# A change to a kernel

A Trainium2 kernel in Tile for eight cores. Each change is traced through the code before it is run; then its result is given, and at the end why.

## The inputs

From the reference program:

~~~python
D_MODEL = 1024
BATCH = 1
SEQ = 512
DEPTH = 2
HEAD_DIM = 64
GRID_W = 64
Q_BLOCK = 128
EPS = 1e-6
NEG_BIG = -1e30
F_MIN = 1e-6
A_HEADS = 6
A_KV_HEADS = 2
ROPE_THETA = 10000.0
B_HEADS = 4
B_KEY_DIM = 64
B_CHUNK = 64
C_HEADS = 6
C_KV_HEADS = 2
C_BRANCHES = ((128, 1), (512, 4), (2048, 16))
D_FF = 2816
CONV_W = 3
A_W = A_HEADS * HEAD_DIM
B_W = B_HEADS * HEAD_DIM
B_K = B_HEADS * B_KEY_DIM
C_W = C_HEADS * HEAD_DIM
MIX_W = A_W + B_W + C_W
SPLITS = (A_W, A_KV_HEADS * HEAD_DIM, A_KV_HEADS * HEAD_DIM,
          B_K, B_K, B_K, B_W, B_W,
          C_W, C_KV_HEADS * HEAD_DIM, C_KV_HEADS * HEAD_DIM)
IN_W = sum(SPLITS)
kernel_name = "hybrid_parallel_rope_hgrn2_dilated_encoder"
_drawn_inputs = setup_float32
def setup_float32(seed: int = 0) -> dict:
    key = jax.random.key(0)
    ks = jax.random.split(key, 20)
    nrm = lambda k, shape, s: jax.random.normal(k, shape, jnp.float32) * s
    return {
        "x": nrm(ks[0], (BATCH, SEQ, D_MODEL), 1.0),
        "c": nrm(ks[1], (BATCH, D_MODEL), 1.0),
        "w_ada": nrm(ks[2], (DEPTH, D_MODEL, 6 * D_MODEL), D_MODEL ** -0.5),
        "b_ada": nrm(ks[3], (DEPTH, 6 * D_MODEL), 0.01),
        "norm_g": 1.0 + nrm(ks[4], (DEPTH, 2, D_MODEL), 0.01),
        "w_in": nrm(ks[5], (DEPTH, D_MODEL, IN_W), D_MODEL ** -0.5),
        "a_q_norm": 1.0 + nrm(ks[6], (DEPTH, HEAD_DIM), 0.01),
        "a_k_norm": 1.0 + nrm(ks[7], (DEPTH, HEAD_DIM), 0.01),
        "b_lb": nrm(ks[8], (2, DEPTH, B_K), 0.5),
        "b_out_norm": 1.0 + nrm(ks[9], (DEPTH, HEAD_DIM), 0.01),
        "c_q_norm": 1.0 + nrm(ks[10], (DEPTH, HEAD_DIM), 0.01),
        "c_k_norm": 1.0 + nrm(ks[11], (DEPTH, HEAD_DIM), 0.01),
        "w_out": nrm(ks[12], (DEPTH, MIX_W, D_MODEL), MIX_W ** -0.5),
        "w_up": nrm(ks[13], (DEPTH, D_MODEL, 2 * D_FF), D_MODEL ** -0.5),
        "conv_w": nrm(ks[14], (DEPTH, CONV_W, 2 * D_FF), CONV_W ** -0.5),
        "conv_b": nrm(ks[15], (DEPTH, 2 * D_FF), 0.01),
        "w_down": nrm(ks[16], (DEPTH, D_FF, D_MODEL), D_FF ** -0.5),
    }
def setup_float32(seed=0):
    import zlib
    import numpy as np
    out = dict(_drawn_inputs(seed))
    spreads = {}
    factors = {'norm_g': 4.774,
     'a_q_norm': 8.0,
     'a_k_norm': 8.0,
     'b_out_norm': 8.0,
     'c_q_norm': 8.0,
     'c_k_norm': 8.0,
     'conv_b': 7.222}
    for name, (base, spread) in spreads.items():
        noise = np.random.default_rng([zlib.crc32(name.encode()), seed]).standard_normal(out[name].shape)
        drawn = base * np.exp(spread * noise) if base else spread * noise
        out[name] = __import__('jax').numpy.asarray(drawn.astype(out[name].dtype))
    for name, factor in factors.items():
        out[name] = (out[name] * factor).astype(out[name].dtype)
    return out
def setup_inputs():
    return {k: jnp.asarray(v).astype(jnp.bfloat16) for k, v in setup_float32(0).items()}
~~~

## The kernel

This version passes the check below. Parts that the changes do not touch are left out, as marked.

~~~python
# ... lines 1 to 6 stand in the diff
BF = mybir.dt.bfloat16
F32 = mybir.dt.float32
F16 = mybir.dt.float16
U8 = mybir.dt.uint8
ALL = [list(range(8))]
EPS = 1e-6
NEG = -1e30
FLOOR = float(np.log(1e-6) - np.log1p(-1e-6))
STRIP = 640
NSC = 9
def input_shard_spec():
    return {
        "w_ada": (None, None, ("core_a", "core_b", "hbm")),
        "b_ada": (None, ("core_a", "core_b", "hbm")),
    }
def _core_tables():
    inv = 10000.0 ** (-np.arange(0, 32, 2, dtype=np.float64) / 32)
    t = np.arange(512)
    def tab(ts):
        ar = (ts // 64)[:, None] * inv
        ac = (ts % 64)[:, None] * inv
        c = np.concatenate([np.cos(ar), np.cos(ar), np.cos(ac), np.cos(ac)], 1)
        s = np.concatenate([-np.sin(ar), np.sin(ar), -np.sin(ac), np.sin(ac)], 1)
        return c, s
    slopes = 2.0 ** (-8.0 * np.arange(1, 7) / 6)
    rope = np.zeros((8, 128, 2, 6, 64))
    strip = np.zeros((8, 128, 3, STRIP))
    sca = np.zeros((8, 128, NSC))
    for r in range(8):
        g, h = r // 2, r % 2
        tiles = [t[128 * k:128 * k + 128] for k in range(4)]
        tiles += [256 * h + 128 * j + np.arange(128) for j in range(2)]
        for b, ts in enumerate(tiles):
            if g < 2:
                c, s = tab(ts)
                rope[r, :, 0, b], rope[r, :, 1, b] = c, s
            else:
                rope[r, :, 0, b] = 1.0
        if g >= 2:
            d = np.abs(256 * h + np.arange(128)[:, None] - np.arange(STRIP)[None] + 128)
            cnt = (d <= 64) * 1.0 + ((d <= 256) & (d % 4 == 0)) + ((d <= 1024) & (d % 16 == 0))
            lc = np.where(cnt > 0, np.log(np.maximum(cnt, 1.0)), NEG)
            for e in range(3):
                strip[r, :, e] = np.maximum(lc - slopes[3 * (g - 2) + e] * d, NEG)
        sca[r, :, 0:7] = np.array([1.0 if g < 2 else 0.0, 0.0 if g < 2 else 1.0, 1.0 - h, float(h),
                                   -float(h), 1.0 - 2 * h, 2.0 * h - 1])[None]
        low = np.arange(128) < 64
        sca[r, :, 7] = np.where(low, -1.0, 1.0)
        sca[r, :, 8] = low
    per = np.concatenate([sca, rope.reshape(8, 128, 768)], 2)
    return per.astype(np.float32), strip.reshape(8, 128, 3 * STRIP).astype(np.float32)
def _masks():
    i = np.arange(128)
    s, t = i[:, None] % 64, np.arange(64)[None, :]
    out = np.zeros((2, 128, 4, 64), np.uint8)
    side = np.zeros((2, 128, 3, 256), np.float16)
    u = np.arange(256)
    for h in range(2):
        out[h, :, 0] = (s // 8 == t // 8) & ((s <= t) if h == 0 else (s >= t))
        for n, m in enumerate((8, 16, 32)):
            same = s // (2 * m) == t // (2 * m)
            sl, tl = s % (2 * m) < m, t % (2 * m) < m
            out[h, :, n + 1] = same & ((sl & ~tl) if h == 0 else (~sl & tl))
        for n, m in enumerate((64, 128)):
            side[h, :, n] = (u % (2 * m) < m) == (h == 0)
        side[h, :, 2] = ((i < 64) == (h == 0))[:, None]
    return out.reshape(2, 128, 256), side.reshape(2, 128, 768)
class _Tile:
    def __init__(self, make, prev, name):
        self.make, self.prev, self.name, self.t, self.acc = make, prev, name, None, []
    def __getitem__(self, k):
        if self.t is None:
            self.t = self.make()
        return self.t[k]
class _Op:
    __slots__ = ("engs", "cost", "fn", "deps", "succ", "dma", "cp", "left", "ready", "end", "inst", "n", "lat", "prio")
class _Plan:
    def __init__(self):
        self.ops, self.tags = [], {}
    def tile(self, pool, shape, dt, name, tag=None, n=1, **kw):
# ... lines 87 to 92 left out
        hist.append(t)
        return t
    def add(self, engs, cost, fn, r=(), w=(), after=(), dma=0.0, lat=0.0, prio=0.0):
        o = _Op()
        o.engs = engs if isinstance(engs, tuple) else (engs,)
        o.cost = cost if isinstance(cost, tuple) else (cost,) * len(o.engs)
        o.fn, o.dma, o.lat, o.n, o.succ, o.inst, o.prio = fn, dma, lat, len(self.ops), [], None, prio
        deps = set(a for a in after if a is not None)
        for keys, wr in ((r, False), (w, True)):
            for key in keys:
                t, sub = key if isinstance(key, tuple) else (key, None)
                for p, psub, pw in t.acc:
                    if (wr or pw) and (sub is None or psub is None or sub == psub):
                        deps.add(p)
                if t.prev is not None:
                    deps.update(p for p, _, _ in t.prev.acc)
        for keys, wr in ((r, False), (w, True)):
            for key in keys:
                t, sub = key if isinstance(key, tuple) else (key, None)
                t.acc.append((o, sub, wr))
        deps.discard(o)
        o.deps = list(deps)
        for d in deps:
            d.succ.append(o)
        self.ops.append(o)
        return o
    def run(self):
# ... lines 120 to 128 left out
        while avail:
# ... lines 130 to 153 left out
            for s in o.succ:
                s.left -= 1
                s.ready = max(s.ready, o.end + (0.13 if s.engs == (e,) else 0.2))
                if not s.left:
                    avail.append(s)
            order.append((st, len(order), o, e))
# ... lines 160 to 165 left out
def kernel(tc, ins, outs):
    nc = tc.nc
    out = outs[0]
    pid = nc.partition_id()
    g, h, mx, kv = pid // 2, pid % 2, pid // 4, (pid // 2) % 2
# ... lines 171 to 179 left out
    V, S, G, T = nc.vector, nc.scalar, nc.gpsimd, nc.tensor
    ET = mybir.EngineType
    P = _Plan()
    DA = ("DVE", "ACT")
    with tc.sbuf_pool(name="sb", bufs=1) as sb, tc.psum_pool(name="ps", bufs=1) as pp, \
            tc.tile_pool(name="dr", bufs=1, space=bass.MemoryType.DRAM) as dp:
        def st(shape, dt, name, tag=None, n=1):
            return P.tile(sb, shape, dt, name, tag, n)
        def bank(tag, shape, dt=F32, n=1):
# ... lines 189 to 192 left out
            class _View:
                def __getitem__(self, k):
                    v = t[:, 0:size]
                    if pat:
                        v = v.rearrange(pat, **dict(zip("bc", shape[2:])))
# ... lines 198 to 209 left out
        def copy(e, o, i):
            return V.tensor_copy(o, i) if e == "DVE" else S.activation(o, i, AF.Copy)
# ... lines 212 to 215 left out
        def warm(n, after, rhs=None, key=None, into=None):
            pz = into or ps("S", [128, 512])
# ... lines 218 to 221 left out
            return P.add("PE", 0.23 * n, go, r=[idh, key or side], w=[pz.key], after=after)
        def load(dst, src, w, dma, r=(), after=(), eng="SP", dyn=False, gate=(), chain=False, prio=0.0):
            if chain:
                queued = dma
                if window[0] > 50:
                    after = tuple(after) + tuple(bulk[-1:])
                for b_ in reversed(bulk):
                    if queued >= window[0]:
                        gate = tuple(gate) + (b_,)
                        break
                    queued += b_.dma
            def go(e):
                i = (nc.sync if e == "SP" else nc.scalar).dma_start(out=dst(), in_=src())
                for gt in gate:
                    if gt is not None:
                        tc.add_manual_dep(i.ins, gt.inst.ins.name,
                                          mybir.DependencyInfo(mybir.DependencyClass.Sync, mybir.DependencyReason.DATA),
                                          reason="load window")
                return i
            o = P.add(eng, 0.5 if dyn else 0.4, go, r=r, w=w, after=tuple(after) + tuple(gate) , dma=dma, prio=prio)
            if chain:
                bulk.append(o)
            return o
        def coll(sends, shared, r, w, dma, lat=0.0):
            def go(e):
                gr, sh = sends(), shared()
                with tc.collective(replica_groups=ALL, shared_outs=[t for ts in sh for t in ts], sems=len(gr)) as cc:
                    incs = []
                    for sem, bc in zip(cc.sems, gr):
                        inc = 0
                        for o, i, kw in bc:
                            inc += cc.remote_dma_broadcast_einops(o, i, remote_sem=sem, **kw)
                        incs.append(inc)
                    for sem, inc, ts in zip(cc.sems, incs, sh):
                        z = cc.wait_inc(sem, inc, acquire=ts)
                    return z
            return P.add("POOL", 0.1, go, r=r, w=w, dma=dma, lat=lat)
# ... lines 259 to 261 left out
        rank = iter(range(1000000, 0, -1000))
        early = lambda *a, **k: load(*a, prio=float(next(rank)), **k)
        wada, win, wout, wup, wdn = [None] * 2, [None] * 2, [None] * 2, [None] * 2, [None] * 2
        def load_ada(l, ks=range(4), gate=(), chain=False, ld=load, eng="SP"):
            if wada[l] is None:
                wada[l] = st([128, 8, 768], BF, f"wada{l}", "big")
            w = wada[l]
            for k in ks:
                ld(lambda k=k: w[:, 2 * k:2 * k + 2, :],
                   lambda k=k: ins["w_ada"][l].rearrange("(p a) n -> p a n", a=8)[:, 2 * k:2 * k + 2, :],
                   [(w, k)], 1.2, gate=gate, chain=chain, eng=eng)
        cT = st([128, 8], BF, "cT")
        early(lambda: cT[:], lambda: ins["c"][0, :].rearrange("(p a) -> p a", a=8), [cT], 0.06, eng="ACT")
        two = st([128, 2, 128], F32, "two")
        early(lambda: two[:].rearrange("p a b -> p (a b)"), lambda: two_d[:, :], [two], 0.36, eng="ACT")
        c2 = lambda: two[:, 0, :]
        idf = lambda: two[:, 1, :]
        xb = st([128, 512], BF, "xb")
        for s in range(2):
            early(lambda s=s: xb[64 * s:64 * s + 64, :],
                  lambda s=s: ins["x"][0].rearrange("(hh r) c -> hh r c", hh=2)[:, bass.ds(pid * 32, 32), 512 * s:512 * s + 512],
                  [(xb, s)], 0.2, dyn=True)
        vr = st([44, 128], BF, "vr")
        vs = st([4, 128], BF, "vs")
        P.add("DVE", 0.1, lambda e: V.memset(vs[:], 0.0), w=[vs], prio=2e6)
        early(lambda: vr[0:32, :], lambda: ins["norm_g"][:, :, :].rearrange("l i (a n) -> (l i a) n", n=128), [(vr, 1)], 0.05, eng="SP")
        early(lambda: vr[32:44, :], lambda: ins["b_ada"][:, :].rearrange("l (j n) -> (l j) n", n=128), [(vr, 2)], 0.05, eng="SP")
        load_ada(0, (0,), ld=early, eng="ACT")
        load_ada(0, (1, 2, 3), ld=early)
        per = st([128, NSC + 768], F32, "per")
        early(lambda: per[:], lambda: per_d[bass.ds(pid, 1), :, :].rearrange("o p n -> p (o n)"), [per], 1.2, dyn=True)
        gains = st([128, 2, 4, 64], BF, "gains")
        for n, k in enumerate(("a_q_norm", "a_k_norm", "c_q_norm", "c_k_norm")):
# ... lines 295 to 302 left out
        def load_win(l, gates, chain=False, js=(1, 2, 3, 4, 5, 0, 6), load=load):
            if win[l] is None:
                win[l] = st([128, 8, 640], BF, f"win{l}", "win")
            w = win[l]
            wr = ins["w_in"][l].rearrange("(a p) n -> p a n", p=128)
            for j in js:
                o, n, src, key = WIN[j]
                load(lambda o=o, n=n: w[:, :, o:o + n], lambda n=n, src=src: wr[:, :, bass.ds(src(), n)],
# ... lines 311 to 314 left out
        o64 = st([128, 128], BF, "o64")
        idh = st([128, 128], F16, "idh")
        idb = st([128, 128], BF, "idb")
# ... lines 318 to 331 left out
        P.add("DVE", 0.15, lambda e: V.tensor_copy(idh[:], idf()), r=[two], w=[idh])
        P.add("DVE", 0.15, lambda e: V.tensor_copy(idb[:], idf()), r=[two], w=[idb])
        X = st([128, 512], F32, "X")
        P.add("DVE", 0.3, lambda e: V.tensor_copy(X[:], xb[:]), r=[xb], w=[X])
        def rms_send(Gs, SH, gk, after=(), src=None):
            src = src or X
# ... lines 338 to 340 left out
            for c in range(2):
                cc = slice(256 * c, 256 * c + 256)
                P.add("ACT", 0.4, lambda e, c=c, cc=cc: S.activation(sq_[:], src[:, cc], AF.Square, accum_out=ss[:, 3 * c:3 * c + 1]),
                      r=[(src, c)], w=[sq_, (ss, 3 * c)], after=after)
# ... lines 345 to 349 left out
            pmo = P.add("PE", 0.4, pm_, r=[two, (ss, 0), (ss, 3)], w=[pm.key])
            P.add("ACT", 0.2, lambda e: S.activation(ss[:, 1:2], pm[:], AF.Ln, bias=eps[:, 0:1]), r=[pm.key, eps], w=[(ss, 1)])
            P.add("ACT", 0.2, lambda e: S.activation(ss[:, 2:3], ss[:, 1:2], AF.Exp, scale=-0.5), r=[(ss, 1)], w=[(ss, 2)])
            P.add("DVE", 0.25, lambda e: V.tensor_scalar(xn[:, 0:256], src[:, 0:256], ss[:, 2:3], None, op0=A.mult), r=[(src, 0), (ss, 2)], w=[(xn, 0)])
            P.add("ACT", 0.4, lambda e: S.activation(xn[:, 256:512], src[:, 256:512], AF.Copy, scale=ss[:, 2:3]), r=[(src, 1), (ss, 2)], w=[(xn, 1)])
            hs = st([128, 8, 2, 32], F16, "hs", n=2)
            for q in range(2):
# ... lines 357 to 360 left out
                tro = P.add("PE", 0.25, tr, r=[(xn, q), idh], w=[pt.key])
                eng = ("DVE", "ACT")[q]
                for s in range(2):
                    if Gs is None:
                        P.add(eng, 0.3, lambda e, s=s, q=q, pt=pt: copy(
                            e, hs[:, 4 * s + 2 * q:4 * s + 2 * q + 2].rearrange("p a h f -> p a (h f)"),
                            pt[:, :, 64 * s:64 * s + 64]), r=[pt.key], w=[(hs, (s, q))])
                    else:
                        for j in range(2):
# ... lines 370 to 376 left out
                            P.add(eng, 0.25, ev, r=[pt.key] + gk, w=[(hs, a)])
# ... lines 378 to 381 left out
        def gather(hs, name):
            hT = st([128, 8, 512], F16, name)
            def sends():
                hv = hT[:].rearrange("p a (h r f) -> p a h r f", h=2, r=8)
                return [[(hv[:, 4 * s:4 * s + 4, hh], hs[:, 4 * s:4 * s + 4, hh, :], dict(repeat="R p a f -> S p a R f"))
                         for hh in range(2)] for s in range(2)]
            o = tuple(p for p, _, w_ in hs.acc if w_)
            coll(sends, lambda: [[hT[:, 4 * s:4 * s + 4, :]] for s in range(2)], [hs], [hT], 2.9)
            return hT, o
        def first_exchange(hs, m0, mg):
            hT = st([128, 8, 512], F16, "hTa")
            def sends():
                hv = hT[:].rearrange("p a (h r f) -> p a h r f", h=2, r=8)
                x = [[(hv[:, :, hh], hs[:, :, hh, :], dict(repeat="R p a f -> S p a R f"))] for hh in range(2)]
                return [x[0], ada_send(m0, mg), x[1]]
            coll(sends, lambda: [[hT[:, :, 0:256]], [mg[:]], [hT[:, :, 256:512]]], [hs, m0], [hT, mg], 3.0)
# ... lines 398 to 403 left out
        hs0 = rms_send(None, None, [], src=xb)
        hs_done = P.ops[-1]
        vT = st([128, 48], F32, "vT")
        for k, (src, n, keys) in enumerate(((vr, 44, [(vr, 1), (vr, 2)]), (vs, 4, [vs]))):
            pv = ps("B", [128, 128], BF)
            P.add("PE", 0.2, lambda e, pv=pv, src=src, n=n: T.transpose(pv[:, 0:n], src[:], idb[0:n, 0:n]), r=keys + [idb], w=[pv.key])
            P.add("DVE", 0.2, lambda e, pv=pv, n=n, k=k: V.tensor_copy(vT[:, 44 * k:44 * k + n], pv[:, 0:n]), r=[pv.key], w=[(vT, k)])
# ... lines 411 to 427 left out
        def ada(l, after=()):
            pa = ps("OT"[l], [128, 6, 2])
            for k in range(4):
                def mm(e, k=k):
                    for a in (2 * k, 2 * k + 1):
                        for j in range(6):
                            i = T.matmul(pa[:, j, :], lhsT=wada[l][:, a, 128 * j:128 * j + 128], rhs=c16[:, a, :],
                                         start=(a == 0 and j == 0), stop=(a == 7 and j == 5))
                    return i
                P.add("PE", 0.65, mm, r=[(wada[l], k), c16], w=[pa.key], after=after)
# ... lines 438 to 440 left out
            def m_(e):
                V.tensor_tensor(m0[:, 0], pa[:, :, 0], vT[:, 32 + 6 * l:38 + 6 * l], op=A.add)
                return V.tensor_tensor(m0[:, 1], pa[:, :, 1], m0[:, 0], op=A.add)
            mo = P.add("DVE", 0.35, m_, r=[pa.key, (vT, 0)], w=[m0])
            return m0, mg, gs, mo
        def ada_send(m0, mg):
            return [(mg[:], m0[:, 1], dict(repeat="R p c -> S p R c"))]
# ... lines 448 to 450 left out
                P.add("DVE", 0.15, lambda e, i=i: V.scalar_tensor_tensor(
                    gs[:, i, :], m(8 + 24 * i, 16 + 24 * i), 1.0, vT[:, (2 * l + i) * 8:(2 * l + i) * 8 + 8],
                    op0=A.add, op1=A.mult), r=[mg, (vT, 0)], w=[(gs, i)])
            return m, gs, mg, mo
        def gate_rows(l, md):
# ... lines 456 to 460 left out
            P.add("PE", 0.3, lambda e: T.transpose(pg[0:48, :], m(0, 48), idf()), r=[mg, two], w=[pg.key])
            P.add("DVE", 0.2, lambda e: V.tensor_copy(mr[:], pg[0:48, :]), r=[pg.key], w=[mr])
            load(lambda: dr[:], lambda: mr[:], [drk], 0.1, r=[mr], after=bulk[-1:])
            gr = st([128, 2, 512], F16, f"gr{l}", "gr")
            for i in range(2):
                load(lambda i=i: gr[:, i, :],
# ... lines 467 to 476 left out
        load(lambda: masks[:].rearrange("p a b -> p (a b)"), lambda: mask_d[bass.ds(h, 1), :, :].rearrange("o p n -> p (o n)"),
             [masks], 0.1, dyn=True, gate=(hs_done,), after=(P.ops[-1],))
        side = st([128, 3, 256], F16, "side")
        load(lambda: side[:].rearrange("p a b -> p (a b)"), lambda: side_d[bass.ds(h, 1), :, :].rearrange("o p n -> p (o n)"),
             [side], 0.6, dyn=True, gate=(hs_done,), after=(P.ops[-1],))
        strip = st([128, 3, STRIP], F32, "strip")
        for e_ in range(3):
            load(lambda e_=e_: strip[:, e_, :], lambda e_=e_: strip_d[bass.ds(pid, 1), :, STRIP * e_:STRIP * e_ + STRIP].rearrange("o p n -> p (o n)"),
                 [(strip, e_)], 1.0, dyn=True, gate=(hs_done,), after=(P.ops[-1],), chain=True)
        cvr = st([16, 384], BF, "cvr")
        P.add("DVE", 0.1, lambda e: V.memset(cvr[:], 0.0), w=[cvr])
        for l in range(2):
            load(lambda l=l: cvr[6 * l:6 * l + 6, 0:352],
                 lambda l=l: ins["conv_w"][l].rearrange("k (b n) -> (k b) n", b=2)[:, bass.ds(pid * 352, 352)],
                 [(cvr, l)], 0.05, dyn=True, gate=(hs_done,), after=bulk[-1:])
        load(lambda: cvr[12:16, 0:352], lambda: ins["conv_b"][:, :].rearrange("l (b n) -> (l b) n", b=2)[:, bass.ds(pid * 352, 352)],
             [(cvr, 2)], 0.05, dyn=True, gate=(hs_done,), after=bulk[-1:])
# ... lines 494 to 503 left out
        def lower_bounds(after):
            P.add("DVE", 0.25, lb_a, r=[vT], w=[lbt], after=after)
            lbo.append(P.add("ACT", 0.2, lambda e: S.activation(lbt[:, 3:4], lbt[:, 2:3], AF.Exp), w=[lbt]))
# ... lines 507 to 517 left out
        def rope_gain(l, eng, after=()):
            E = {"DVE": V, "POOL": G}[eng]
            CG[l] = st([128, 10, 64], F32, f"CG{l}", "CG")
            SG[l] = st([128, 10, 64], F32, f"SG{l}", "SG")
            for qk in range(2):
# ... lines 523 to 535 left out
                P.add(eng, 0.5 if eng == "DVE" else 0.9, cg, r=[per, gq], w=[(CG[l], qk)], after=() if qk else after)
# ... lines 537 to 549 left out
                P.add(eng, 0.9 if eng == "DVE" else 2.0, sg, r=[per, gq], w=[(SG[l], qk)], after=() if qk else after)
        cvT = st([128, 3, 16], F32, "cvT")
        def conv_vectors():
            pc = ps("T", [128, 3, 16], BF)
# ... lines 554 to 557 left out
            P.add("PE", 0.3, pc_, r=[cvr, idb], w=[pc.key])
            P.add("DVE", 0.2, lambda e: V.tensor_copy(cvT[:], pc[:]), r=[pc.key], w=[cvT])
        def load_wout(l, gates):
            wout[l] = t = st([128, 8, 1024], BF, f"wout{l}", "big")
            w = ins["w_out"][l]
            res = []
            for i, r0 in ((0, 0), (2, 640)):
                v = w[r0:r0 + 384, :].rearrange("(g q) n -> q g n", g=2)
                res.append(load(lambda i=i: t[:, i:i + 2, :], lambda v=v: v[0:128], [(t, i)], 1.6, gate=gates, chain=True))
                res.append(load(lambda i=i: t[0:64, 4 + i:6 + i, :], lambda v=v: v[128:192], [(t, 4 + i)], 0.8, gate=gates, chain=True))
            res.append(load(lambda: t[64:128, 4:8, :], lambda: w[384:640, :].rearrange("(g q) n -> q g n", g=4), [(t, 9)], 1.6, gate=gates, chain=True))
            return res
        def load_wup(l, gates):
            wup[l] = t = st([128, 8, 704], BF, f"wup{l}", "wup")
            w = ins["w_up"][l].rearrange("(a p) n -> p a n", p=128)
            return [load(lambda b=b: t[:, :, 352 * b:352 * b + 352], lambda b=b: w[:, :, bass.ds(pid * 352 + 2816 * b, 352)],
                         [(t, b)], 2.2, dyn=True, gate=gates, chain=True) for b in range(2)]
        def load_wdn(l, pieces, gates):
            if wdn[l] is None:
                wdn[l] = st([128, 3, 8, 1024], BF, f"wdn{l}", "wdn")
# ... lines 578 to 580 left out
            for j in pieces:
                m, k = j // 4, j % 4
                n = 128 if m < 2 else 96
                res.append(load(lambda m=m, n=n, k=k: t[0:n, m, 2 * k:2 * k + 2, :],
# ... lines 585 to 589 left out
        def mixer(l, hT):
# ... lines 591 to 601 left out
            first = P.add("PE", 1.3, halves(pf, 448), r=[hT] + wkeys(l, 0), w=[pf.key])
            pk = [ps("S", [128, 2, 192]) for _ in range(2)]
            pqa = ps("O", [128, 2, 192])
            for tt in range(4):
# ... lines 606 to 610 left out
                P.add("PE", 0.9, rows, r=[hT] + wkeys(l, 1), w=[(pk[tt // 2].key, tt % 2)])
            for j in range(2):
# ... lines 613 to 617 left out
                P.add("PE", 0.9, rowq, r=[hT] + wkeys(l, 2), w=[(pqa.key, j)])
            P.add("PE", 1.3, halves(pq, 512), r=[hT] + wkeys(l, 4), w=[pq.key])
# ... lines 620 to 633 left out
                P.add("DVE", 0.2, lambda e: V.tensor_scalar(fm[:], xm[:], lbt[:, 1:2], lbt[:, 2:3], op0=A.mult, op1=A.max), r=[xm, lbt], w=[fm])
# ... lines 635 to 637 left out
            P.add(DA, (0.34, 0.3), lambda e: copy(e, q16[:], pq[:]), r=[pq.key], w=[q16])
            b = st([128, 256], F32, "bcum")
            P.add("DVE", 0.6, lambda e: V.tensor_tensor_scan(b[:], ones[:, 0:1].to_broadcast([128, 256]), lf[:], 0.0, op0=A.mult,
                                                             op1=A.subtract if l == 0 else A.add), r=[lf, ones], w=[b])
            Xs = st([128, 256], F32, "Xs")
            P.add("DVE", 0.4, lambda e: V.scalar_tensor_tensor(Xs[:], lf[:], sca(3 if l == 0 else 4), b[:], op0=A.mult, op1=A.add), r=[lf, b, per], w=[Xs])
# ... lines 644 to 652 left out
            for n in range(2):
                P.add(DA, (0.35, 0.4), lambda e, n=n: copy(e, VI[:, 2 * n:2 * n + 2, :], pk[n][:, :, 64:192]), r=[pk[n].key], w=[(VI, n)])
            es = []
            bt = st([128, 1], F32, "bt")
            P.add("DVE", 0.1, lambda e: V.tensor_scalar(bt[:], b[:, 255:256], sca(8), None, op0=A.mult), r=[b, per], w=[bt])
            for n in range(3):
# ... lines 659 to 673 left out
                P.add("DVE", 0.35, lambda e, ee=ee, qq=qq: V.tensor_tensor(qq[:], ee[:], q16[:].unsqueeze(1).to_broadcast([128, 2, 256]), op=A.mult),
                      r=[q16, ee], w=[qq])
# ... lines 676 to 683 left out
                es.append((qq, ee))
# ... lines 685 to 699 left out
            pgo = P.add("PE", 1.0, pg_, r=[hT] + wkeys(l, 3) + wkeys(l, 2), w=[pg.key])
# ... lines 701 to 708 left out
            P.add(("DVE", "POOL"), (0.35, 0.6), lambda e: TT(e).tensor_tensor(
                bs[HI, :, 64:96], gx[HI, :].rearrange("p (s f) -> p s f", f=32),
                gb[HI, :].rearrange("p (s f) -> p s f", f=32), op=A.mult), r=[gx, gb], w=[(bs, 1)])
            for grp in ((1, 2), (3, 0)):
                for k in range(2):
# ... lines 714 to 716 left out
                    def lev(e, grp=grp, k=k, pl=pl, lo_=lo_, hi_=hi_):
                        for x, n in enumerate(grp):
                            for blk in range(4):
# ... lines 720 to 725 left out
                                p0 = 64 * (blk % 2)
                                i = T.matmul(pl[p0:p0 + 64, x, blk // 2, :], lhsT=lhs, rhs=rhs, start=True, stop=True)
                        return i
                    P.add("PE", 0.5 if 0 not in grp else 0.9, lev, r=list(es[0]) if grp == (1, 2) else [em, ep] + list(es[1]), w=[pl.key])
                    for x, n in enumerate(grp):
# ... lines 731 to 735 left out
            for k in range(2):
# ... lines 737 to 742 left out
                P.add("PE", 0.25, s64, r=[qq1, kk1], w=[p64.key])
                P.add(DA, (0.34, 0.3), lambda e, k=k, p64=p64: copy(e, At[:, 2 * k:2 * k + 2, :], p64[:]), r=[p64.key], w=[(At, k)])
# ... lines 745 to 756 left out
            tko = P.add("PE", 0.4, tkk, r=[kk2, idh], w=[pkk.key])
            kkT = st([128, 2, 2, 128], F16, "kkT")
            P.add(DA, (0.34, 0.5), lambda e: copy(e, kkT[:], pkk[:]), r=[pkk.key], w=[kkT])
# ... lines 760 to 769 left out
            sto = P.add("PE", 0.6, states, r=[kkT, VI], w=[pS.key])
            for k in range(2):
                P.add(("ACT", "DVE")[k], (0.3, 0.27)[k], lambda e, k=k: copy(e, ST[64 * k:64 * k + 64, k], pS[64 * k:64 * k + 64]), r=[pS.key], w=[(ST, k)])
# ... lines 773 to 784 left out
            P.add("PE", 0.8, outs_, r=[VI, ST, qq2, At], w=[po.key])
# ... lines 786 to 793 left out
            for u, sl, n, qk_keys in ((0, slice(0, 4), 4, [(QK, 0), (QK, 1)]), (1, slice(4, 10), 6, [(QK, 2)])):
# ... lines 795 to 797 left out
                P.add("DVE", 0.8 * c, lambda e, sl=sl: V.tensor_tensor(T1[:, sl, :], QK[:, sl, :], CG[l][:, sl, :], op=A.mult),
                      r=qk_keys + [(CG[l], cgk)], w=[(T1, u)])
# ... lines 800 to 804 left out
                P.add("DVE", 0.75 * c, lambda e, sl=sl: V.tensor_reduce(s10[:, sl], sq[:, sl, :], axis=AX.X, op=A.add), r=[(sq, u)], w=[(s10, u)])
                P.add("ACT", 0.2, lambda e, sl=sl: S.activation(s10[:, sl], s10[:, sl], AF.Ln, scale=1.0 / 64.0, bias=eps[:, 0:1]), r=[eps], w=[(s10, u)])
                P.add("ACT", 0.2, lambda e, sl=sl: S.activation(s10[:, sl], s10[:, sl], AF.Exp, scale=-0.5), w=[(s10, u)])
                P.add("DVE", 0.75 * c, lambda e, sl=sl: V.tensor_tensor(T1[:, sl, :], T1[:, sl, :], T2[:, sl, :], op=A.add), r=[(T2, u)], w=[(T1, u)])
                P.add("DVE", 0.75 * c, lambda e, sl=sl, n=n: V.tensor_tensor(QN[:, sl, :], T1[:, sl, :], s10[:, sl].unsqueeze(2).to_broadcast([128, n, 64]), op=A.mult),
                      r=[(T1, u), (s10, u)], w=[(QN, u)])
# ... lines 811 to 815 left out
                P.add("PE", 0.11 * n, trn, r=[(QN, u), idh], w=[pT.key])
                dst = kT if u == 0 else qT
                P.add(DA, (0.08 * n, 0.12 * n), lambda e, u=u, pT=pT: copy(
# ... lines 819 to 823 left out
            for j in range(2):
                probs = []
                for e3 in range(3):
                    sc = ps("S", [128, 512])
# ... lines 828 to 830 left out
                    P.add("PE", 0.3, lambda e, j=j, e3=e3, sc=sc: T.matmul(sc[:], lhsT=qT[:, 3 * j + e3, :], rhs=kT[:], start=True, stop=True),
# ... lines 832 to 834 left out
                    smo = P.add("DVE", 0.63, lambda e, j=j, e3=e3, sc=sc, sm=sm, sv=sv: V.tensor_tensor_reduce(
                        sm[:], sc[:], strip[:, e3, 128 - 128 * j:640 - 128 * j], -1.0, 3e38, A.add, A.min, sv[:, 0:1]),
                        r=[sc.key, (strip, e3)], w=[sm, (sv, 0)])
# ... lines 838 to 840 left out
                    probs.append(pe)
                oXY = ps("OB"[j], [128, 256])
                den = ps("NS"[j], [128, 256])
                for e3, pe in enumerate(probs):
# ... lines 845 to 849 left out
                    P.add("PE", 0.43, tr4, r=[pe, idh], w=[pt.key])
                    PT = st([128, 4, 128], F16, "PT", n=3)
                    P.add(DA, (0.35, 0.5), lambda e, PT=PT, pt=pt: copy(e, PT[:].rearrange("p a b -> p (a b)"), pt[:].rearrange("p a b -> p (a b)")),
                          r=[pt.key], w=[PT])
                    def pvm(e, PT=PT, oXY=oXY, den=den, e3=e3):
                        p0, c0 = ((0, 0), (64, 0), (0, 128))[e3]
                        for t, lhs in ((oXY, lambda i: VI[:, i, 0:64]), (den, lambda i: on16[:])):
                            for i in range(4):
                                z = T.matmul(t[p0:p0 + 64, c0:c0 + 128], lhsT=lhs(i), rhs=PT[:, i, :], start=(i == 0), stop=(i == 3))
                        return z
                    last_pv = P.add("PE", 0.6, pvm, r=[PT, VI, on16], w=[(oXY.key, e3), (den.key, e3)])
# ... lines 861 to 868 left out
                P.add("DVE", 0.25, lambda e, j=j, oXY=oXY: V.tensor_tensor(xs[:, 4 * j:4 * j + 4, :].rearrange("p s f -> p (s f)"), oXY[:, 0:128], rd[:, j, 0:128], op=A.mult),
                      r=ok + [(rd, j)], w=[(xs, j)])
                P.add("DVE", 0.25, lambda e, j=j, oXY=oXY: V.tensor_tensor(ys[:, 4 * j:4 * j + 4, :].rearrange("p s f -> p (s f)"), oXY[0:64, 128:256], rd[0:64, j, 128:256], op=A.mult),
                      r=ok + [(rd, j)], w=[(ys, j)])
                ys0, yso = yso, P.ops[-1]
            br = st([128, 8, 96], F16, "br")
            bro = P.add("DVE", 0.6, lambda e: V.tensor_scalar(bs[HI, :, 0:64].rearrange("p s (h f) -> p h s f", h=2),
                                                              po[HI, :].rearrange("p (h s f) -> p h s f", h=2, s=8), 0.125, None, op0=A.mult),
                        r=[po.key], w=[(bs, 0)], after=(smo,))
            coll(lambda: [[(br[HI], bs[HI], dict(rearrange="R p S f -> S p R f"))]], lambda: [[br[HI]]], [bs], [br], 0.3, 2.0)
            XT = st([128, 8, 32], F16, "XT")
            YT = st([128, 8, 32], F16, "YT")
            coll(lambda: [[(XT[:], xs[:], dict(rearrange="R p S f -> S p R f"))], [(YT[0:64], ys[:], dict(rearrange="R p S f -> S p R f"))]],
                 lambda: [[XT[:]], [YT[0:64]]], [xs, ys], [XT, (YT, 0)], 0.3, 1.9)
            of = st([128, 4, 64], F32, "of")
            osq = st([128, 256], BF, "osq", "gx")
# ... lines 885 to 887 left out
            P.add("DVE", 0.35, lambda e: V.tensor_tensor(of[HI], bv(0), bv(1), op=A.add), r=[br], w=[of], after=(ys0,))
            P.add("DVE", 0.35, lambda e: V.tensor_tensor(osq[HI], fl(of), fl(of), op=A.mult), r=[of], w=[osq])
            pm = ps("B", [128, 256])
            ofo = P.add("PE", 0.25, lambda e: T.matmul(pm[:], lhsT=o64[HI, :], rhs=osq[HI, :], start=True, stop=True), r=[o64, osq], w=[pm.key])
            P.add("ACT", 0.3, lambda e: S.activation(rl[HI], pm[HI], AF.Ln, bias=eps[HI, 1:2]), r=[pm.key, eps], w=[rl], after=(lno,))
            P.add("ACT", 0.3, lambda e: S.activation(rl[HI], rl[HI], AF.Exp, scale=-0.5), w=[rl])
            P.add("DVE", 0.4, lambda e: V.scalar_tensor_tensor(fl(of), fl(of), vT[HI, 46 + l:47 + l], rl[HI], op0=A.mult, op1=A.mult),
                  r=[vT, rl], w=[of])
            P.add("DVE", 0.35, lambda e: V.tensor_tensor(YT[HI], of[HI].rearrange("p g (d f) -> p (g d) f", d=2), br[HI, :, 64:96], op=A.mult),
                  r=[of, br], w=[(YT, 1)])
            warm(2, (last_pv,))
            warm(WARM[0], (last_pv, ofo))
            pw = [ps(t, [128, 256]) for t in "ON"]
            for c in range(2):
                def proj(e, c=c):
                    for kt in range(8):
                        src = (XT if kt < 4 else YT)[:, 2 * (kt % 4):2 * (kt % 4) + 2, :].rearrange("p d f -> p (d f)")
                        for s in range(2):
                            i = T.matmul(pw[c][64 * s:64 * s + 64, :], lhsT=src, rhs=wout[l][:, kt, 512 * s + 256 * c:512 * s + 256 * c + 256],
                                         start=(kt == 0), stop=(kt == 7))
                    return i
                last_pj = P.add("PE", 1.0, proj, r=[XT, YT, wout[l]], w=[pw[c].key])
            warm(WARM[1], (last_pj,))
            return pw, first, yso, bro
        def resid(pw, gr, i):
            t = st([128, 512], F32, "rt", "yd")
            for c in range(2):
                cc = slice(256 * c, 256 * c + 256)
                P.add("DVE", 0.35, lambda e, c=c, cc=cc: V.tensor_tensor(t[:, cc], pw[c][:], gr[:, i, cc], op=A.mult),
                      r=[pw[c].key, (gr, (i, 0)), (gr, (i, 1))], w=[(t, c)], after=(P.ops[-1],) if c else ())
                P.add("DVE", 0.35, lambda e, cc=cc: V.tensor_tensor(X[:, cc], t[:, cc], X[:, cc], op=A.add), r=[(t, c)], w=[(X, c)])
        def ffn(l, hT, before, loads):
            FT = []
            pre = P.add("ACT", 1.28, lambda e: S.preload_act_table_set("silu_and_others"), after=before)
            cv = lambda m, kind, b, n: (lambda c: cvT[0:n, m, c:c + 1])(6 * l + kind * 2 + b if kind < 3 else 12 + 2 * l + b)
            last = None
            pus = [ps("BS"[b], [128, 512]) for _ in range(3) for b in range(2)]
            for i_, s in ((0, 0), (1, 0), (2, 0), (0, 1), (1, 1), (2, 1), (3, 0), (3, 1), (4, 0), (4, 1), (5, 0), (5, 1)):
                m, b = i_ // 2, i_ % 2
                n = 128 if m < 2 else 96
                def up(e, m=m, n=n, b=b, s=s, pu=pus[i_]):
                    for a in range(4 * s, 4 * s + 4):
                        i = T.matmul(pu[0:n, :], lhsT=wup[l][:, a, 352 * b + 128 * m:352 * b + 128 * m + n], rhs=hT[:, a, :],
                                     start=(a == 0), stop=(a == 7))
                    return i
                P.add("PE", 1.0, up, r=[hT, (wup[l], b)], w=[pus[i_].key], prio=1e5 - 1e3 * len(P.ops) / 100)
            for m in range(3):
                n = 128 if m < 2 else 96
                cs_ = []
                for b in range(2):
                    pu = pus[2 * m + b]
                    c1 = st([128, 512], F32, "c1", ("t0", "t1", "t2", "sm_0")[(2 * m + b) % 4])
                    P.add("ACT", 0.65, lambda e, m=m, b=b, n=n, c1=c1, pu=pu: S.activation(
                        c1[0:n, :], pu[0:n, :], AF.Identity, scale=cv(m, 1, b, n), bias=cv(m, 3, b, n)), r=[pu.key, cvT], w=[c1])
                    def taps(e, m=m, b=b, n=n, c1=c1, pu=pu):
                        V.scalar_tensor_tensor(c1[0:n, 1:512], pu[0:n, 0:511], cv(m, 0, b, n), c1[0:n, 1:512], op0=A.mult, op1=A.add)
                        return V.scalar_tensor_tensor(c1[0:n, 0:511], pu[0:n, 1:512], cv(m, 2, b, n), c1[0:n, 0:511], op0=A.mult, op1=A.add)
                    P.add("DVE", 1.25, taps, r=[pu.key, cvT], w=[c1])
                    cs_.append(c1)
                sl = st([128, 512], F16, "sl", n=1)
                P.add("ACT", 0.5, lambda e, n=n, sl=sl, c=cs_[0]: S.activation(sl[0:n, :], c[0:n, :], AF.Silu), r=[cs_[0]], w=[sl], after=(pre,))
                ac = st([128, 512], F16, "ac", f"qq{m}")
                last = P.ops[-1]
                P.add("DVE", 0.6, lambda e, n=n, sl=sl, c=cs_[1], ac=ac: V.tensor_tensor(ac[0:n, :], c[0:n, :], sl[0:n, :], op=A.mult),
                             r=[cs_[1], sl], w=[ac])
                ft = st([128, 8, 64], F16, "ft", f"e{m}")
                fc = P.ops[-1]
                coll(lambda n=n, ft=ft, ac=ac: [[(ft[0:n].rearrange("p r (h f) -> p r h f", h=2),
                                                  ac[0:n].rearrange("p (h s f) -> p h s f", h=2, s=8),
                                                  dict(rearrange="R p h S f -> S p R h f"))]],
                     lambda n=n, ft=ft: [[ft[0:n]]], [ac], [ft], 0.36)
                FT.append(ft)
                if l == 0:
                    loads[m](fc)
            post = P.add("ACT", 1.28, lambda e: S.preload_act_table_set("natural_log_exp_and_others"), after=(last,))
            pd = [ps(t, [128, 256]) for t in "ON"]
            for m in range(3):
                n = 128 if m < 2 else 96
                for c in range(2):
                    def down(e, m=m, n=n, c=c):
                        for r in range(8):
                            for s in range(2):
                                o = 512 * s + 256 * c
                                i = T.matmul(pd[c][64 * s:64 * s + 64, :], lhsT=FT[m][0:n, r, :], rhs=wdn[l][0:n, m, r, o:o + 256],
                                             start=(m == 0 and r == 0), stop=(m == 2 and r == 7))
                        return i
                    dn = P.add("PE", 0.95, down, r=[FT[m]] + [(wdn[l], (m, k)) for k in range(4)], w=[pd[c].key])
                if m == 0 and l == 0:
                    a1 = ada(1, (dn,))
# ... lines 977 to 982 stand in the diff
                h1 = st([128, 8, 512], F16, "hTb")
                for a in range(8):
                    def md(e, a=a):
                        if e == "ACT":
                            return S.activation(h1[:, a, :], xg0[:, a, :], AF.Identity, scale=gs[:, 0, a:a + 1], bias=m(a, a + 1))
                        return V.tensor_scalar(h1[:, a, :], xg0[:, a, :], gs[:, 0, a:a + 1], m(a, a + 1), op0=A.mult, op1=A.add)
                    mdo = P.add(DA, (0.33, 0.72), md, r=[xg0, (gs, 0), mg], w=[(h1, a)])
                rope_gain(0, "DVE", (mdo,))
            else:
                hs1 = rms_send(lambda a: gs[:, 0, a:a + 1], lambda a: m(a, a + 1), [(gs, 0), mg], table)
                h1, g1 = gather(hs1, "hTb")
            gg = g1 if l else ()
            if l:
                load_wout(l, gg)
            window[0] = 2.5 if l else 100.0
            if not l:
                load_wout(l, gg)
            if not l:
                gr = gate_rows(l, mods[l])
            load_wup(l, gg)
            if l:
                gr = gate_rows(l, mods[l])
            load_wdn(l, range(1) if l == 0 else range(4), gg)
            window[0] = 2.5
            pw, first, xa, bro = mixer(l, h1)
            if l == 0:
                load_wdn(0, (1,), (bro,))
            load_wdn(l, range(2, 6) if l == 0 else range(4, 8), (xa,))
            if l == 0:
                lower_bounds((first,))
            resid(pw, gr, 0)
            hs2 = rms_send(lambda a: gs[:, 1, a:a + 1], lambda a: m(24 + a, 25 + a), [(gs, 1), mg])
            before = tuple(P.ops[-8:]) + ((lbo[0],) if l == 0 else ())
# ... lines 1016 to 1021 stand in the diff
                rope_gain(1, "POOL")
            pd, post = ffn(l, h2, before, (
                lambda o: load_wdn(0, (9, 10), (o,)),
                lambda o: load_wdn(0, (11,), (o,)),
                lambda o: load_win(1, (o,), chain=True)))
# ... lines 1027 to 1045 stand in the diff
~~~

## The check

Each version is built for the chip and then run in the instruction-level simulator with its race detector on. The run must end, and the outputs must be finite and agree with the reference within bounds. A version can fail by a data race, a semaphore race, a deadlock, NaN or inf, wrong values, a read of memory that it has not written, or a refusal by the build. The simulator fills memory that was never written with NaN and refuses most reads of bytes that still belong to an earlier tile. Tile gives a tile its slot at its first write; tiles of one tag take their slots in the order in which the code first writes them, while other ready work may be reordered; a deadlock over slots is found when the kernel is built. The race detector takes semaphore waits and drains, with what follows from them, as order. Queue order serves between TensorE's matmuls and transposes, except in the row-tile case below; on another engine it does not order a compute instruction's write after an earlier compute instruction's read, whatever the distance. It also counts as data races, when nothing orders them, two engines on one PSUM bank and 32-partition quadrant, reads included; two matmuls from different row tiles of one tiling mode into one bank and quadrant; and two Pool instructions in which different Q7 cores both read or both write the same 16 partitions, the cores being counted from each operand's start partition. A wait on an engine's compute instruction covers its earlier compute instructions. Most reads of SBUF or PSUM bytes last written under another tensor's name are refused, padding included.

## Change 1, to the kernel above

~~~diff
--- before.py
+++ after.py
@@ -1,6 +1,7 @@
 import numpy as np
 import concourse.bass as bass
 from concourse import mybir
+from concourse.libnrt import PhysicalAddress, get_dma_mask_from_physical, logical_to_physical_core_id
 A = mybir.AluOpType
 AF = mybir.ActivationFunctionType
 AX = mybir.AxisListType
@@ -977,6 +978,7 @@
                     coll(lambda: [ada_send(a1[0], a1[1])], lambda: [[a1[1][:]]], [a1[0]], [a1[1]], 0.1)
                     mods[1] = ada_vec(1, *a1)
             return pd, post
+        idle = [()]
         def layer(l, table=()):
             m, gs, mg, mo = mods[l]
             if l == 0:
@@ -1016,6 +1018,7 @@
             if l == 0:
                 conv_vectors()
             h2, g2 = gather(hs2, "hTa")
+            idle[0] = g2
             load_wdn(l, range(8, 12) if l else range(6, 9), g2)
             if l == 0:
                 load_ada(1, gate=g2, chain=True)
@@ -1027,19 +1030,35 @@
             resid(pd, gr, 1)
             return (post,)
         layer(1, layer(0))
-        xo = st([128, 512], BF, "xo", "xb")
         fo = st([128, 8, 512], BF, "fo", "hTb")
         cols = [slice(256 * k, 256 * k + 256) for k in range(2)]
+        P.add("DVE", 1.2, lambda e: V.memset(fo[:, 1:8, :], 0.0), w=[(fo, 2)], after=idle[0])
         for k, c in enumerate(cols):
-            P.add(("DVE", "ACT"), (0.2, 0.35), lambda e, c=c: copy(e, xo[:, c], X[:, c]), r=[(X, k)], w=[(xo, k)])
-        coll(lambda: [[(fo[:, :, c], xo[:, c], dict(repeat="R p f -> S p R f"))] for c in cols],
-             lambda: [[fo[:, :, c]] for c in cols], [xo], [fo], 3.0)
+            P.add(("DVE", "ACT"), (0.2, 0.35), lambda e, c=c: copy(e, fo[:, 0, c], X[:, c]), r=[(X, k)], w=[(fo, k)])
+        with tc.manual_schedule(engines={ET.PE, ET.Activation, ET.DVE, ET.SP}):
+            P.run()
+        with tc.collective(replica_groups=ALL, shared_outs=[fo[:, 1:8, c] for c in cols], sems=2) as cc:
+            for arm in tc.SwitchCoreId([ET.Pool], n=128):
+                rank = arm.logical % 8
+                incs = []
+                for r in range(8):
+                    peer = logical_to_physical_core_id(arm.logical - rank + r, arm.node_id_4)
+                    to = logical_to_physical_core_id(arm.logical - rank, arm.node_id_4)
+                    mask = get_dma_mask_from_physical(peer, to)
+                    incs.append(bin(mask).count("1"))
+                    if r == rank and rank:
+                        pa = PhysicalAddress.from_phys(to, node_id=arm.node_id_4)
+                        for k, c in enumerate(cols):
+                            cc.remote_dma(fo[:, rank, c], fo[:, 0, c], remote_sem=cc.sems[k], pid=pa.pnc, routing_id=pa.rid,
+                                          dma_engine_mask=mask)
+                if rank == 0:
+                    cc.wait_entry_barrier(synchronizes=[fo[:, 1:8, c] for c in cols])
+                    for k, c in enumerate(cols):
+                        cc.wait_inc(cc.sems[k], sum(incs[1:]), acquire=[fo[:, 1:8, c]])
         for k, c in enumerate(cols):
             for s in range(2):
                 for hh in range(2):
                     p0 = 64 * s + 32 * hh
-                    eng = "SP" if s == 0 else "ACT"
-                    load(lambda s=s, hh=hh, k=k: out[0, 256 * hh:256 * hh + 256, 512 * s + 256 * k:512 * s + 256 * k + 256].rearrange("(r f) c -> f r c", r=8),
-                         lambda p0=p0, c=c: fo[p0:p0 + 32, :, c], [], 0.4, r=[(fo, k)], eng=eng)
-        with tc.manual_schedule(engines={ET.PE, ET.Activation, ET.DVE, ET.SP}):
-            P.run()
+                    (nc.sync if s == 0 else nc.scalar).dma_start(
+                        out=out[0, 256 * hh:256 * hh + 256, 512 * s + 256 * k:512 * s + 256 * k + 256].rearrange("(r f) c -> f r c", r=8),
+                        in_=fo[p0:p0 + 32, :, c])
~~~

### Trace

1. The hunks in order.
 - Import: three helpers from `concourse.libnrt`.
 - `idle = [()]`, then `idle[0] = g2` after the gather of `hs2` in each layer. This is a list of plan operations and allocates no memory.
 - Tail: `xo` (tag "xb") goes. `fo` keeps tag "hTb" and shape [128, 8, 512] bf16.
 - A DVE memset writes `fo[:, 1:8, :]`, and DVE/ACT copies write `fo[:, 0, c]`.
 - `P.run()` moves ahead of a collective that is written by hand with two semaphores. Each nonzero rank sends two column halves to rank 0, and rank 0 waits.
 - The eight output DMAs are now issued outside the plan.

2. Names. `rank = arm.logical % 8` rebinds the `rank = iter(range(1000000, 0, -1000))` of the same function, and `early` reads it through `next(rank)`. Could a late `early` call meet an integer? `early` evaluates `float(next(rank))` when it is called, while the plan is being built. The rebinding comes after `P.run()`, and the later `load_ada(1, gate=g2, chain=True)` uses the default `ld=load`. The operation lambdas have also all run by then, so rebinding `k`, `c` and `r` reaches none of them. Closed.

3. The memset: `P.add("DVE", 1.2, ... V.memset(fo[:, 1:8, :], 0.0), w=[(fo, 2)], after=idle[0])`. After both layers, `idle[0]` holds layer 1's `g2`, the writers of `hs2`. The operand is 7 × 512 = 3584 bf16 elements in SBUF on all 128 partitions, which is legal on VectorE.
 The memset makes the first write of `fo`, so `fo` takes its slot here. Does the slot still belong to layer 1's `h1` ("hTb")? `add` runs `deps.update(p for p, _, _ in t.prev.acc)`, and it is called after both layers are planned, so every reader of `h1` is already recorded. Those readers are mixer matmuls, the residual and `hs2` come after the mixer's result, and nothing after them reads `h1`. Bytes per partition are 8 × 512 × 2 = 8192 for both tiles, so the slot does not grow. No cycle: the readers of `h1` need nothing from `fo`.

4. The copies. `copy(e, fo[:, 0, c], X[:, c])` writes columns 0–255 with k = 0 and columns 256–511 with k = 1, in slot 0 only. The memset covers slots 1–7. The keys 0, 1 and 2 create no dependency between them, and none is needed, because the byte ranges differ: slot 0 is bytes 0–1023 and the memset is 1024–8191. The reads `(X, k)` follow the last `resid`, as they did for `xo`. F32 to bf16 conversion is legal on both engines.

5. The "xb" tag. Without `xo`, only `xb` uses it among the printed lines. A tile with no successor has no later tile waiting on it.

6. The sends, run by hand. On rank 0, at r = 0 `if r == rank and rank` is false because rank is 0, so nothing is sent. At r = 1..7 r differs from rank, so nothing is sent again, and `incs` ends with eight counts.
 On rank 3, only r = 3 passes. `peer` is its own physical core, `to` is rank 0's, and two transfers go out: `fo[:, 3, c]` on rank 0 from `fo[:, 0, c]` here, the first on `cc.sems[0]`, the second on `cc.sems[1]`. On rank 7, slot 7 likewise. The seven senders fill slots 1–7 once each, with no overlap.

7. The count on rank 0. `cc.wait_inc(cc.sems[k], sum(incs[1:]), ...)` adds the mask popcounts of r = 1..7, and each mask comes from the same (peer, to) pair that the sender uses for `dma_engine_mask`. Each semaphore takes one transfer per sender, so k = 0 and k = 1 each get that sum if a transfer raises the semaphore once per masked engine. The Trainium skill's DMA page has each participating engine post a +1 after its data, which fits. It also warns that two DMAs sharing a semaphore can fill an intermediate count before one has landed. Here the wait is for the full total, and no later transfer uses these semaphores, so a full count means all seven landed. A count above what arrives would be a hang, and no printed line shows one.

8. Can a remote write reach rank 0 before its memset? `shared_outs=[fo[:, 1:8, c] ...]` declares exactly the bytes the memset wrote, and Tile tracks that write. Rank 0 issues `cc.wait_entry_barrier(synchronizes=...)` over the same ranges, while senders call only `cc.remote_dma`. Whether `remote_dma` itself waits for entry is inside the collective, whose code is not printed. The earlier `coll` also calls its send method and `wait_inc` with no explicit barrier call, so sending inside the context is the printed protocol. The explicit call stands only in the arm that sends nothing. No printed line leaves the memset unordered with the arrivals.

9. Output DMAs. On rank 0 they read `fo[p0:p0 + 32, :, c]`: slots 1–7 after `acquire=[fo[:, 1:8, c]]`, slot 0 after the tracked copies. p0 takes 0, 32, 64, 96 and k takes 0, 1, so eight DMAs cover all 512 × 1024 outputs with the same index map as before. With r = 8 slots, slot r gives rows 32-long in each half, matching `pid * 32` in the load of `xb`. They are traced outside `manual_schedule`, and Tile supplies their waits.

10. Ranks 1–7. Their slots 1–7 hold the memset's zeros and no peer writes them, so nothing is unwritten, NaN or racing. Slot 0 is read by both the outgoing transfer and the output DMA, two reads. But their `out` holds their own rows in rank 0's place and zeros elsewhere. Does the check compare those copies? The printed check says only that the outputs agree with the reference. `input_shard_spec` names inputs only, and `out` is full size on every core, so a replicated result may be read from core 0. Rank 0's copy is complete. This remains the open point.

11. Forecast. Slots, names, coverage and counts agree with the printed lines, and no schedule was found to race or read unwritten bytes. The riskiest new access is the remote write into rank 0's `fo[:, 1:8]`. It is closed by the `shared_outs` of the collective and, for the readers, by `wait_inc` on the full sum. The main remaining danger is wrong values, should the copies of ranks 1–7 be compared; a hang by a mismatched count comes next. A pass is the likelier result.

Verdict before the run: it passes the check (chance of passing: 66 in 100).

### Result

The version passed the check.

## Why change 1 passed

A near version read memory that it had not written, or went out of bounds:

~~~text
concourse.bass_interp.WorkerFailure: Worker process crashed during simulation: 3 (exit code 1), 4 (exit code 1), 7 (exit code 1)
Worker 3 raised RuntimeError: Attempt to read data for sbuf tensor fo_2_2150 (id: 249) accessed memory that's potentially conflicting with
- hTb_1_1314 (line 93, id: 153)
(The other workers' errors are in this exception's `raised`, and on stderr.)
~~~

From that version to this one:

~~~diff
--- before.py
+++ after.py
@@ -979,4 +979,5 @@
                     mods[1] = ada_vec(1, *a1)
             return pd, post
+        idle = [()]
         def layer(l, table=()):
             m, gs, mg, mo = mods[l]
@@ -1018,4 +1019,5 @@
                 conv_vectors()
             h2, g2 = gather(hs2, "hTa")
+            idle[0] = g2
             load_wdn(l, range(8, 12) if l else range(6, 9), g2)
             if l == 0:
@@ -1031,4 +1033,5 @@
         fo = st([128, 8, 512], BF, "fo", "hTb")
         cols = [slice(256 * k, 256 * k + 256) for k in range(2)]
+        P.add("DVE", 1.2, lambda e: V.memset(fo[:, 1:8, :], 0.0), w=[(fo, 2)], after=idle[0])
         for k, c in enumerate(cols):
             P.add(("DVE", "ACT"), (0.2, 0.35), lambda e, c=c: copy(e, fo[:, 0, c], X[:, c]), r=[(X, k)], w=[(fo, k)])
~~~

The easiest place to break is ranks 1 to 7. The switch lets only nonzero ranks send, all to rank 0, so no peer writes slots 1 to 7 of `fo` on any other core. Yet every core issues the eight output DMAs, and each reads `fo[p0:p0 + 32, :, c]`, all eight slots. The copies `copy(e, fo[:, 0, c], X[:, c])` fill slot 0 alone. `fo` takes tag "hTb", so the other seven slots would still hold layer 1's gathered tile.

The near version lacks only the memset and the `idle` lines that time it. Worker 3's message says that a read of `fo_2_2150` met bytes of `hTb_1_1314`. The pushes read slot 0 alone, so the only printed reads of slots 1 to 7 on that core are the output DMAs. The rule is the check's: most reads of bytes last written under another tensor's name are refused.

`V.memset(fo[:, 1:8, :], 0.0)` writes 7 x 512 elements per partition under `fo`'s name; with slot 0 all 8192 bytes per partition of the tile are covered. Its `add` takes the old tile's accesses as dependencies through `t.prev.acc`.

On rank 0 the fourteen pushes, two column halves from each of seven senders, replace the zeros. `cc.wait_inc` by default executes nothing: it declares the count, and later reads of the acquired slots wait for it. After the switch the join pads the other arms to rank 0's total, so ranks 1 to 7 do not hang.

On a chip. No chip run of this version is shown, and a pass in the simulator leaves that open.

The trace in hindsight. The forecast was right. Step 10 decided it: on ranks 1 to 7 slots 1 to 7 hold the memset's zeros, so "nothing is unwritten". That is exactly the access the near version failed on, although step 11 ranked the remote write into rank 0 as riskier. The result settles three doubts for the simulator: the incomplete copies of ranks 1 to 7 did not fail the check (step 10), the announced count is met (step 7), and the detector found no race between memset and arrivals (step 8). Step 8 rested on collective code that is not printed, and step 7 did not cover the padding of the other arms at the join. Step 3 relies on the left-out lines that set `prev`.

To carry over. When an all-to-all broadcast becomes a gather to one core, check on every other core who writes each slot that the unchanged output DMAs still read, under the new tile's name.
